# A change to a kernel

A Trainium2 kernel in Tile. Each change is traced through the code before it is run; then its result is given, and at the end why.

## The inputs

From the reference program:

~~~python
D_MODEL = 2048
BATCH = 1
SEQ = 256
DEPTH = 1
FOX_HEADS = 8
FOX_HD = 128
FOX_WIDTH = FOX_HEADS * FOX_HD
Q_BLOCK = 128
MLSTM_HEADS = 4
MLSTM_DQK = 128
MLSTM_DV = 256
MLSTM_QK_WIDTH = MLSTM_HEADS * MLSTM_DQK
MLSTM_V_WIDTH = MLSTM_HEADS * MLSTM_DV
MLSTM_CHUNK = 64
D_FF = 5632
CONV_W = 3
EPS = 1e-6
OFF_FQ = 0
OFF_FK = OFF_FQ + FOX_WIDTH
OFF_FV = OFF_FK + FOX_WIDTH
OFF_FF = OFF_FV + FOX_WIDTH
OFF_MQ = OFF_FF + FOX_HEADS
OFF_MK = OFF_MQ + MLSTM_QK_WIDTH
OFF_MV = OFF_MK + MLSTM_QK_WIDTH
OFF_MO = OFF_MV + MLSTM_V_WIDTH
OFF_MI = OFF_MO + MLSTM_V_WIDTH
OFF_MF = OFF_MI + MLSTM_HEADS
OFF_GA = OFF_MF + MLSTM_HEADS
OFF_GM = OFF_GA + D_MODEL
D_IN = OFF_GM + D_MODEL
kernel_name = "hybrid_fox_mlstm_convffn"
_drawn_inputs = setup_inputs
def setup_inputs(seed: int = 0) -> dict:
    key = jax.random.key(seed)
    ks = jax.random.split(key, 20)
    nrm = lambda k, shape, s: jax.random.normal(k, shape, jnp.float32) * s
    L = DEPTH
    return {
        "x": nrm(ks[0], (BATCH, SEQ, D_MODEL), 1.0),
        "norm1_g": 1.0 + nrm(ks[1], (L, D_MODEL), 0.1),
        "w_in": nrm(ks[2], (L, D_MODEL, D_IN), D_MODEL ** -0.5),
        "fox_f_bias": jnp.linspace(1.0, 4.0, FOX_HEADS, dtype=jnp.float32)[None] + nrm(ks[3], (L, FOX_HEADS), 0.1),
        "q_norm_g": 1.0 + nrm(ks[4], (L, FOX_HD), 0.1),
        "k_norm_g": 1.0 + nrm(ks[5], (L, FOX_HD), 0.1),
        "m_i_bias": nrm(ks[6], (L, MLSTM_HEADS), 0.1),
        "m_f_bias": jnp.linspace(3.0, 6.0, MLSTM_HEADS, dtype=jnp.float32)[None] + nrm(ks[7], (L, MLSTM_HEADS), 0.1),
        "m_norm_g": 1.0 + nrm(ks[8], (L, MLSTM_HEADS, MLSTM_DV), 0.1),
        "w_proj_a": nrm(ks[9], (L, FOX_WIDTH, D_MODEL), FOX_WIDTH ** -0.5),
        "w_proj_m": nrm(ks[10], (L, MLSTM_V_WIDTH, D_MODEL), MLSTM_V_WIDTH ** -0.5),
        "w_out": nrm(ks[11], (L, D_MODEL, D_MODEL), D_MODEL ** -0.5),
        "norm2_g": 1.0 + nrm(ks[12], (L, D_MODEL), 0.1),
        "w_up": nrm(ks[13], (L, D_MODEL, 2 * D_FF), D_MODEL ** -0.5),
        "conv_w": nrm(ks[14], (L, CONV_W, 2 * D_FF), CONV_W ** -0.5),
        "conv_b": nrm(ks[15], (L, 2 * D_FF), 0.02),
        "w_down": nrm(ks[16], (L, D_FF, D_MODEL), D_FF ** -0.5),
    }
def setup_inputs(seed=0):
    import zlib
    import numpy as np
    out = dict(_drawn_inputs(seed))
    spreads = {}
    factors = {'q_norm_g': 3.284, 'k_norm_g': 2.945, 'm_i_bias': 200.0, 'conv_b': 4.05}
    for name, (base, spread) in spreads.items():
        noise = np.random.default_rng([zlib.crc32(name.encode()), seed]).standard_normal(out[name].shape)
        drawn = base * np.exp(spread * noise) if base else spread * noise
        out[name] = __import__('jax').numpy.asarray(drawn.astype(out[name].dtype))
    for name, factor in factors.items():
        out[name] = (out[name] * factor).astype(out[name].dtype)
    return out
~~~

## The kernel

This version passes the check below. Parts that the changes do not touch are left out, as marked.

~~~python
from contextlib import ExitStack
import numpy as np
import concourse.bass as bass
import concourse.tile as tile
from concourse import mybir
from concourse._compat import with_exitstack
from concourse.masks import make_causal_mask, make_identity, make_upper_triangular
F32 = mybir.dt.float32
F32R = mybir.dt.float32r
BF16 = mybir.dt.bfloat16
AF = mybir.ActivationFunctionType
ALU = mybir.AluOpType
AX = mybir.AxisListType
P = 128
D = 2048
S = 256
KD = D // P
FH, FD = 8, 128
MH, MDK, MDV = 4, 128, 256
FOXW = FH * FD
MW = MH * MDV
DFF = 5632
NF = DFF // P
EPS = 1e-6
# ... lines 25 to 30 stand in the diff
CST = C_CONV + 2 * NF * 4
@with_exitstack
def trunk(ctx: ExitStack, tc: tile.TileContext, a):
    nc = tc.nc
    const = ctx.enter_context(tc.tile_pool(name="const", bufs=1))
    wpool = ctx.enter_context(tc.tile_pool(name="wpool", bufs=3))
    big = ctx.enter_context(tc.tile_pool(name="big", bufs=1))
    work = ctx.enter_context(tc.tile_pool(name="work", bufs=2))
    dram = ctx.enter_context(tc.tile_pool(name="dram", bufs=1, space=bass.MemoryType.DRAM))
    psacc = ctx.enter_context(tc.tile_pool(name="psacc", bufs=4, space=bass.MemoryType.PSUM))
    psaux = ctx.enter_context(tc.tile_pool(name="psaux", bufs=4, space=bass.MemoryType.PSUM))
    def acc_tile(name):
# ... lines 43 to 75 stand in the diff
        nc.sync.dma_start(raws[i][:, c], src[:, c])
    def split_sub(j):
        if j >= len(subs_of) or j in subs:
            return
# ... lines 80 to 92 stand in the diff
                src.rearrange("p (i c) -> p i c", i=2), ALU.subtract,
            )
        elif kind == "b21":
            src = raw[:, 1536:]
            nc.vector.tensor_tensor(sums[:, 1024:1536], raw[:, 1024:1536], sums[:, :512], ALU.subtract)
        elif kind == "t13":
            src = sums[:, :1024]
            nc.vector.tensor_tensor(sums[:, 1536:], raw[:, 1536:], sums[:, 1024:1536], ALU.subtract)
        else:
            src = sums[:, 1024:]
        wh = wpool.tile([P, 1024], F32R, tag="wh", bufs=3, name=f"wh{j}")
        wl = wpool.tile([P, 1024], F32R, tag="wl", bufs=3, name=f"wl{j}")
        nc.scalar.activation(wh[:, :n], src, AF.Copy)
        nc.vector.tensor_tensor(wl[:, :n], src, wh[:, :n].bitcast(F32), ALU.subtract)
        subs[j] = (wh[:, :n], wl[:, :n])
    state = {"sub": 0}
    def next_sub(ahead=2):
        j = state["sub"]
        state["sub"] = j + 1
        i = subs_of[j][0]
        for c in range(i, i + 3):
            load_chunk(c)
        for q in range(j, j + ahead):
            split_sub(q)
        return subs.pop(j)
    tasks = []
    def run_tasks(n):
        for _ in range(min(n, len(tasks))):
            tasks.pop(0)()
    def put(hi, lo, src, scale=None):
        if scale is None:
            nc.scalar.activation(hi, src, AF.Copy)
            nc.vector.tensor_tensor(lo, src, hi.bitcast(F32), ALU.subtract)
        else:
            nc.scalar.activation(hi, src, AF.Copy, scale=scale)
# ... lines 128 to 136 stand in the diff
        for tok in range(2):
            t = slice(tok * P, (tok + 1) * P)
            for o, w in zip(outs[tok], wh):
                mm(o, act[k][:, 1, t], w, first, False)
            for o, w in zip(outs[tok], wh):
                mm(o, act[k][:, 0, t], w, False, False)
            for o, w in zip(outs[tok], wl):
                mm(o, act[k][:, 0, t], w, False, last)
    def block_b(name, act, n_k, n, k0=0, per_chunk=1, pool=acc_tile):
        outs = [[pool(f"{name}_{tok}")[:, :n]] for tok in range(2)]
        for k in range(0, n_k, 2):
            wh, wl = next_sub()
            for q in range(2):
                ws = slice(q * n, (q + 1) * n)
                product_b(
                    outs, act, k0 + k + q, [wh[:, ws]], [wl[:, ws]],
                    k + q == 0, k + q == n_k - 1,
                )
            if k % 4 == 2:
                run_tasks(per_chunk)
        return [o[0] for o in outs]
    def products_a(z, act, ks, wh, wl, first, last):
        for q, k in enumerate(ks):
# ... lines 160 to 172 stand in the diff
        nc.vector.tensor_tensor(t, t, z[:, :S], ALU.add)
        return t
# ... lines 175 to 184 stand in the diff
    nc.vector.memset(warm, 0.0)
    ps_warm = aux_tile("ps_warm")
    for _ in range(9):
        nc.tensor.matmul(ps_warm, warm[:, :P], warm, start=True, stop=True)
    first = small("first", [P, 1], 1)
    nc.vector.memset(first, 0.0)
    nc.scalar.activation(first, first, AF.Square)
    ident = const.tile([P, P], F32, name="ident")
    make_identity(nc, ident)
# ... lines 194 to 211 left out
    for i in range(3):
        nc.gpsimd.affine_select(
            out=sel, in_=sel, compare_op=ALU.not_equal, fill=1.0, base=-32 * i,
            pattern=[[-1, FH], [0, P]], channel_multiplier=1,
# ... lines 216 to 228 left out
    rb = const.tile([P, S], F32, name="rb")
    r1, r2 = const.tile([P, 2], F32, name="r1"), const.tile([P, 2], F32, name="r2")
    def add_square(x, first):
        if first:
            nc.scalar.activation(sq, x, AF.Square)
            return
        t = scratch("t2", [P, S], tag="u1k", bufs=5)
        nc.scalar.activation(t, x, AF.Square)
        nc.gpsimd.tensor_tensor(sq, sq, t, ALU.add)
    def norm(r):
        ps = aux_tile("ps_norm")
        for tok in range(2):
            mm(ps[:, tok : tok + 1], sq[:, tok * P : (tok + 1) * P], ones[:, :1], True, True)
        v = small("v", [P, 2], 1)
        rsqrt_mean(r, ps[:, :2], D, v)
    def as_rows(r):
        dg = scratch("dg", [P, S], tag="u1k", bufs=5)
        for tok in range(2):
            nc.vector.tensor_scalar_mul(dg[:, tok * P : (tok + 1) * P], ident, r[:, tok : tok + 1])
# ... lines 248 to 254 stand in the diff
            r = r1[:, tok : tok + 1]
            if c0:
                nc.vector.scalar_tensor_tensor(
                    out=g16[:, tok, :], in0=z[tok][:, :NG], scalar=r, in1=rows, op0=ALU.mult,
                    op1=ALU.add,
                )
            nc.scalar.activation(og[:, tok, at : at + n - c0], z[tok][:, c0:n], AF.Sigmoid, scale=r)
    z = [[acc_tile(f"mog{c}_{tok}")[:, :n] for c, n in enumerate(MOG[:2])] for tok in range(2)]
    for k in range(KD):
# ... lines 264 to 274 stand in the diff
    at4 = const.tile([P, 2, MH], F32, name="at4")
    em = const.tile([P, 2, MH], F32, name="em")
    logf = const.tile([P, 2, 12], F32, name="logf")
    Fs = const.tile([P, 2, 12], F32, name="Fs")
    aT, rowM = small("aT", [MH, S], 1), small("rowM", [MH, S], 1)
    def gates_a():
        x = g16[:, :, :12]
        e, u, l, c = (small(n, [P, 2, 12], 1) for n in ("ge", "gu", "gl", "gc"))
        nc.vector.scalar_tensor_tensor(
            out=c, in0=x, scalar=-1.0, in1=x, op0=ALU.mult, op1=ALU.min
# ... lines 285 to 288 left out
        nc.vector.scalar_tensor_tensor(
            out=c, in0=u, scalar=-1.0, in1=e, op0=ALU.add, op1=ALU.subtract
# ... lines 291 to 297 left out
    def gates_b():
        ps = aux_tile("ps_F")
# ... lines 300 to 311 left out
        psn, psa = aux_tile("ps_nF"), aux_tile("ps_a")
        for tok in range(2):
            t = slice(tok * P, (tok + 1) * P)
            mm(psn[: 3 * 32, t], parts[:, tok].rearrange("p i h -> p (i h)"), ident, True, True)
            mm(psa[:MH, t], at4[:, tok, :], ident, True, True)
# ... lines 317 to 319 left out
    def gates_c():
        ps = aux_tile("ps_M")
        for tok in range(2):
            mm(ps[:, tok * MH : (tok + 1) * MH], rowM[:, tok * P : (tok + 1) * P],
               ident[:MH, :MH], True, True)
        bf16_parts([MT[32 * i : 32 * i + MH, :] for i in range(3)], rowM)
        m = small("m", [P, 2, MH], 1)
        nc.vector.tensor_tensor(
            m, Fs[:, :, FH:12], ps[:, : 2 * MH].rearrange("p (t h) -> p t h", h=MH), ALU.add
# ... lines 329 to 335 stand in the diff
    mv = big.tile([P, 2, MH, MDV + 2], F32, tag="mv", name="mv")
    nc.gpsimd.memset(mv[:, :, :, MDV:], 1.0)
    def transpose4(src, name):
        ps = aux_tile(name)
        for i in range(4):
            nc.tensor.transpose(ps[:, i * P : (i + 1) * P], src[:, i * P : (i + 1) * P], ident)
# ... lines 342 to 357 stand in the diff
                c.unsqueeze(2).to_broadcast([P, 4, FD]), ALU.mult,
            )
            def finish(tok=tok, qn=qn):
                ps = transpose4(qn, f"ps_{name}{b}{tok}")
                g = cst[:, gcol : gcol + 1]
                out = dst[:, 4 * b : 4 * b + 4, tok * P : (tok + 1) * P]
# ... lines 364 to 379 stand in the diff
        for q0, n, o in ((0, P, 0), (P, S, P)):
            out = ps[:, o : o + n]
            mm(out, qT[:, h, q0 : q0 + P], kT[:, h, :n], True, False)
            mm(out, sel[:, h, :], nFT[:, :n], False, False)
            mm(ps[:, o + q0 : o + q0 + P], identb, mask_qk, False, True)
        live["s", h] = ps
    def fox1(h):
        ps = live.pop(("s", h))
        p = scratch("p", [P, 512])
        nm, sm = small("nm", [P, 2]), small("sm", [P, 2])
        for i, sl in enumerate((slice(0, P), slice(P, P + S))):
            nc.vector.tensor_reduce(nm[:, i : i + 1], ps[:, sl], AX.X, ALU.max, negate=True)
            nc.scalar.activation(
                p[:, sl], ps[:, sl], AF.Exp, bias=nm[:, i : i + 1], accum_out=sm[:, i : i + 1]
            )
        nc.vector.reciprocal(sm, sm)
        for i, sl in enumerate((slice(0, P), slice(P, P + S))):
            nc.vector.tensor_scalar_mul(p[:, sl], p[:, sl], sm[:, i : i + 1])
        live["p", h] = p
    def fox2(h):
        p = live.pop(("p", h))
        ps = aux_tile(f"ps_t{h}")
        for i in range(3):
            nc.tensor.transpose(ps[:, i * P : (i + 1) * P], p[:, i * P : (i + 1) * P], ident)
        pT = scratch("pT", [P, 512])
        nc.vector.tensor_copy(pT[:, P : 2 * P], ps[:, P : 2 * P])
        nc.vector.tensor_copy(pT[:, 0:P], ps[:, 0:P])
        nc.vector.tensor_copy(pT[:, 2 * P : 3 * P], ps[:, 2 * P : 3 * P])
        live["pT", h] = pT
    def fox3(h):
        pT = live.pop(("pT", h))
        ps = aux_tile(f"ps_o{h}")
# ... lines 412 to 418 stand in the diff
                if 0 <= t - i < n:
                    tasks.append(lambda f=stages[i], h=t - i: f(h))
# ... lines 421 to 436 stand in the diff
        for s0, n, o in ((0, S, 0), (P, P, S)):
            mm(ps[:, o : o + n], mkT[:, h, s0 : s0 + P], mqT[:, h, s0 : s0 + n], True, True)
            mm(pm[:, o : o + n], sel[:, h, :], MT[:, s0 : s0 + n], True, False)
            mm(pm[:, o : o + P], identb, mask_st, False, True)
        live["ks", h] = (ps, pm)
    def ml1(h):
        ps, pm = live.pop(("ks", h))
        w = scratch("wt", [P, 512])
        for i, sl in enumerate((slice(0, S), slice(S, S + P))):
            nc.scalar.activation(
                w[:, sl], pm[:, sl], AF.Exp, bias=at4[:, i, h : h + 1], scale=-1.0
            )
        nc.vector.tensor_tensor(w[:, : S + P], w[:, : S + P], ps[:, : S + P], ALU.mult)
        live["wt", h] = w
    def ml2(h):
        w = live.pop(("wt", h))
        n = MDV + 2
# ... lines 454 to 458 left out
    def ml3(h):
# ... lines 460 to 462 left out
        for tok in range(2):
# ... lines 464 to 471 left out
        for tok in range(2):
            t = slice(tok, tok + 1)
            junk = junk_tile(MDV)
# ... lines 475 to 477 left out
        rsqrt_mean(c, ss, MDV, v)
        nc.vector.tensor_tensor(c, c, dn, ALU.mult)
        for tok in range(2):
            nc.vector.scalar_tensor_tensor(
                out=mo[:, tok * MDV : (tok + 1) * MDV], in0=out[tok][:, :MDV],
                scalar=c[:, tok : tok + 1], in1=og[:, tok, h * MDV : (h + 1) * MDV],
                op0=ALU.mult, op1=ALU.mult,
            )
        live["mo", h] = mo
    def ml4(h):
        mo = live.pop(("mo", h))
        ps = aux_tile(f"ps_mt{h}")
        for tok in range(2):
            for i in range(2):
                nc.tensor.transpose(
                    ps[:, i * S + tok * P : i * S + (tok + 1) * P],
# ... lines 494 to 567 stand in the diff
        nc.gpsimd.memset(u[:, :2], 0.0)
    def up_evac(f, z):
        u = ubuf[f % 3]
        t = halves_added(z)
        nc.vector.tensor_tensor(u[:, 2:], t, rb, ALU.mult)
        w = [cst[:, C_CONV + 4 * f + i : C_CONV + 4 * f + i + 1] for i in range(4)]
        t = scratch("t", [P, S], tag="u1k", bufs=5)
        nc.scalar.activation(t, u[:, 2:], AF.Identity, scale=w[2], bias=w[3])
        for i in (1, 0):
            nc.vector.scalar_tensor_tensor(
# ... lines 578 to 590 stand in the diff
                nc.scalar.activation(sg, t, AF.Silu)
        if j % 2 == 0:
            gv = scratch("gv", [P, 512])
        nc.vector.tensor_tensor(gv[:, (j % 2) * S : (j % 2 + 1) * S], sg, t, ALU.mult)
# ... lines 595 to 692 stand in the diff
def _blocks(w, n, kt=4):
    k, cols = w.shape
    w = w.reshape(k // (kt * P), kt, P, cols // n, n).transpose(3, 0, 2, 1, 4)
    return np.ascontiguousarray(w).reshape(-1, P, kt * n)
def _pairs(w):
    k, n = w.shape
    w = w.reshape(k // (2 * P), 2, P, n // 1024, 2, 512)[:, :, :, :, ::-1]
    return np.ascontiguousarray(w.transpose(3, 0, 2, 1, 4, 5)).reshape(-1, P, 2048)
def _layout(i):
    w_in = np.asarray(i["w_in"])[0]
    o = np.cumsum([0, FOXW, FOXW, FOXW, FH, MH * MDK, MH * MDK, MW, MW, MH, MH, D, D])
    part = [w_in[:, o[n] : o[n + 1]] for n in range(12)]
    fq, fk, fv, ff, mq, mk, mv, mo, mi, mf, ga, gm = part
    mog = np.concatenate([ff, mf, mi, mo], axis=1)
    x = np.asarray(i["x"])[0]
    kp = lambda v: np.asarray(v).reshape(-1, P).T
    w_up = np.asarray(i["w_up"])[0]
    halves = lambda w: np.stack(
        [w[..., :DFF].reshape(*w.shape[:-1], NF, P), w[..., DFF:].reshape(*w.shape[:-1], NF, P)],
        axis=-2,
    ).reshape(*w.shape[:-1], 2 * DFF)
    conv = np.concatenate([np.asarray(i["conv_w"])[0], np.asarray(i["conv_b"])], axis=0)
    conv = halves(conv).reshape(4, 2 * NF, P).transpose(2, 1, 0).reshape(P, -1)
    cst = np.concatenate(
        [kp(i["norm1_g"]), kp(i["norm2_g"]), kp(i["q_norm_g"]), kp(i["k_norm_g"]),
         kp(i["m_norm_g"]), conv], axis=1
    )
    rows = np.concatenate(
        [np.asarray(i[n]).reshape(1, -1) for n in ("fox_f_bias", "m_f_bias", "m_i_bias")],
        axis=1,
    )
    return {
        "x": x,
        "xT": x.reshape(S, KD, P).transpose(2, 1, 0),
        "cst": cst,
        "rows": rows,
        "w_mog0": _blocks(mog[:, : MOG[0] + MOG[1]], MOG[0] + MOG[1], kt=2),
        "w_mog1": _blocks(mog[:, MOG[0] + MOG[1] :], MOG[2]),
# ... lines 731 to 739 stand in the diff
def kernel(**inputs):
    import concourse.bacc as bacc
    from concourse.bass_utils import run_bass_kernel_spmd
    nc = bacc.Bacc("TRN2", target_bir_lowering=False, num_devices=1)
    arrays, aps = {}, {}
    for name, v in _layout(inputs).items():
        v = np.ascontiguousarray(v)
        arrays[f"in_{name}"] = v
        aps[name] = nc.dram_tensor(
            f"in_{name}", v.shape, mybir.dt.from_np(v.dtype), kind="ExternalInput"
        ).ap()
    aps["out"] = nc.dram_tensor("out_y", (S, D), F32, kind="ExternalOutput").ap()
# ... lines 752 to 754 left out
    return np.ascontiguousarray(r.results[0]["out_y"]).reshape(1, S, D)
~~~

## The check

Each version is built for the chip and then run in the instruction-level simulator with its race detector on. The run must end, and the outputs must be finite and agree with the reference within bounds. A version can fail by a data race, a semaphore race, a deadlock, NaN or inf, wrong values, a read of memory that it has not written, or a refusal by the build. The simulator fills memory that was never written with NaN and refuses most reads of bytes that still belong to an earlier tile. Tile gives a tile its slot at its first write; tiles of one tag take their slots in the order in which the code first writes them, while other ready work may be reordered; a deadlock over slots is found when the kernel is built.

## Change 1, to the kernel above

~~~diff
--- before.py
+++ after.py
@@ -25,6 +25,9 @@
 BIG = 1e30
 NG = 16
 MOG = (348, 346, 346)
+PLAIN = "p" * 8
+G_PAIRS = "pSpSpSpp"
+WO_PAIRS = "pSpSpppp"
 Y_PAIRS = "ppp" + "Sp" * 7 + "S" + "pppp"
 N_S = Y_PAIRS.count("S")
 C_G1, C_G2, C_QG, C_KG, C_MG, C_CONV = 0, 16, 32, 33, 34, 42
@@ -43,33 +46,43 @@
         return psacc.tile([P, 512], F32, tag="acc", name=name)
     def aux_tile(name):
         return psaux.tile([P, 512], F32, tag="aux", name=name)
+    def a8(name, shape, dtype=F32):
+        return big.tile([P, *shape], dtype, tag="a8", bufs=15, name=name)
     def scratch(name, shape, tag="w2k", bufs=4):
         return work.tile(shape, F32, tag=tag, bufs=bufs, name=name)
     def junk_tile(n):
-        return work.tile([P, MDV], BF16, tag="junk", bufs=1, name="junk")[:, :n]
+        return work.tile([P, 512], BF16, tag="junk", bufs=1, name="junk")[:, :n]
     def small(name, shape, bufs=4):
         return work.tile(shape, F32, tag=f"s_{name}", bufs=bufs, name=name)
     chunks, subs_of = [], []
     def add_chunk(ap, n, pieces=("whole", "whole")):
         subs_of.extend((len(chunks), i, kind) for i, kind in enumerate(pieces))
-        chunks.append((ap, n))
+        chunks.append((ap, n, ap.tensor.name))
     def add_b(ap, n):
         for i in range(ap.shape[0]):
             add_chunk(ap[i], 4 * n)
     for i in range(8):
         add_chunk(a["w_mog0"][i], 2 * (MOG[0] + MOG[1]))
     add_b(a["w_mog1"], MOG[2])
-    for name in ("w_fox", "w_mqk", "w_mv", "w_g", "w_p", "w_out", "w_up"):
+    def add_pairs(ap, patterns):
+        for i, kind in enumerate("".join(patterns)):
+            pieces = ("b", "b21", "t13", "t24") if kind == "S" else ("whole", "whole")
+            add_chunk(ap[i], 2048, pieces)
+    for name in ("w_fox", "w_mqk", "w_mv"):
         add_b(a[name], 512)
-    for i in range(a["w_dn"].shape[0]):
-        kind = Y_PAIRS[i % len(Y_PAIRS)]
-        add_chunk(a["w_dn"][i], 2048, ("b", "b21", "t13", "t24") if kind == "S" else ("whole", "whole"))
-    raws, subs = {}, {}
+    add_pairs(a["w_g"], [PLAIN] + [G_PAIRS] * 3)
+    add_b(a["w_p"], 512)
+    add_pairs(a["w_out"], [WO_PAIRS] * 2)
+    n = len(subs_of)
+    add_b(a["w_up"], 512)
+    subs_of[n + 1], subs_of[n + 2] = subs_of[n + 2], subs_of[n + 1]
+    add_pairs(a["w_dn"], [Y_PAIRS] * 2)
+    raws, subs, s_tiles = {}, {}, {"of": None}
     n_chunk = len(chunks)
     def load_chunk(i, part=None):
         if i >= n_chunk or (i in raws and part != 1):
             return
-        src, n = chunks[i]
+        src, n, _ = chunks[i]
         if i not in raws:
             raws[i] = wpool.tile([P, 2048], F32, tag="raw", bufs=3, name=f"raw{i}")
         c = slice(0, n) if part is None else slice(part * n // 2, (part + 1) * n // 2)
@@ -80,13 +93,17 @@
         i, s, kind = subs_of[j]
         load_chunk(i)
         if j < KD:
-            put(hT[j][:, 0, :], hT[j][:, 1, :], xT[:, j, :], cst[:, C_G1 + j : C_G1 + j + 1])
+            put(hT[j][:, 0, :], hT[j][:, 1, :], xT[j], cst[:, C_G1 + j : C_G1 + j + 1])
         n = 512 if kind == "b21" else chunks[i][1] // 2
-        raw = raws[i]
+        raw, sums = raws[i], s_tiles.get("sums")
         if kind == "whole":
             src = raw[:, s * n : (s + 1) * n]
         elif kind == "b":
             src = raw[:, 512:1536]
+            if s_tiles["of"] != chunks[i][2]:
+                s_tiles["of"] = chunks[i][2]
+                s_tiles["sums"] = a8(f"sums{i}", [2048])
+            sums = s_tiles["sums"]
             nc.vector.tensor_tensor(
                 sums[:, :1024].rearrange("p (i c) -> p i c", i=2),
                 raw[:, :512].unsqueeze(1).to_broadcast([P, 2, 512]),
@@ -128,9 +145,24 @@
             nc.vector.scalar_tensor_tensor(
                 out=lo, in0=src, scalar=scale, in1=hi.bitcast(F32), op0=ALU.mult, op1=ALU.subtract
             )
-    def operand(name):
-        ts = [big.tile([P, 4, 2, S], F32R, tag="a8", bufs=8, name=f"{name}{i}") for i in range(4)]
-        return [ts[k // 4][:, k % 4] for k in range(KD)]
+    def operand(name, n=KD):
+        ts = [a8(f"{name}{i}", [4, 2, S], F32R) for i in range((n + 3) // 4)]
+        return [ts[k // 4][:, k % 4] for k in range(n)], [
+            ts[m // 2][:, 2 * (m % 2) : 2 * (m % 2) + 2] for m in range(n // 2)
+        ]
+    def put_pair(pair, src):
+        put(pair[:, :, 0, :], pair[:, :, 1, :], src.rearrange("p (k s) -> p k s", k=2))
+    def put_sums(src, dst, keep):
+        a11, a21, a12, a22 = (src[:, i * P : (i + 1) * P] for i in range(4))
+        n = 4 if keep else 3
+        sv = scratch("sv", [P, n * P])
+        s2, s3, s4 = (sv[:, i * P : (i + 1) * P] for i in range(3))
+        s1 = sv[:, 3 * P :] if keep else a21
+        nc.vector.tensor_tensor(s3, a21, a11, ALU.subtract)
+        nc.vector.tensor_tensor(s1, a21, a22, ALU.add)
+        nc.vector.tensor_tensor(s2, s1, a11, ALU.subtract)
+        nc.vector.tensor_tensor(s4, a12, s2, ALU.subtract)
+        put(dst[0], dst[1], sv)
     def mm(out, lhsT, rhs, start, stop):
         nc.tensor.matmul(out, lhsT, rhs, start=start, stop=stop)
     def product_b(outs, act, k, wh, wl, first, last):
@@ -160,13 +192,87 @@
             ws = slice(q * P, (q + 1) * P)
             mm(z, wh[:, ws], act[k].rearrange("p l s -> p (l s)"), first and q == 0, False)
             mm(z[:, :S], wl[:, ws], act[k][:, 0, :], False, last and q == len(ks) - 1)
-    def block_a(name, act, tasks_per_sub=1):
-        z = acc_tile(name)
+    def half_a(z, act, s, tasks_per_sub=1):
+        wh, wl = next_sub()
+        products_a(z, act, range(8 * s, 8 * s + 8), wh, wl, s == 0, s == 1)
+        run_tasks(tasks_per_sub)
+    def block_a(name, act, pool=acc_tile):
+        z = pool(name)
         for s in range(2):
-            wh, wl = next_sub()
-            products_a(z, act, range(8 * s, 8 * s + 8), wh, wl, s == 0, s == 1)
-            run_tasks(tasks_per_sub)
+            half_a(z, act, s)
         return z
+    def s_block(name, pairs, s_ops, pattern, pools, dst, add=True, per_piece=0):
+        q = [[pools[0](f"{name}q{tok}{h}") for h in range(2)] for tok in range(2)]
+        ps, late, left = {}, [], pattern.count("S")
+        n_s = left
+        def prod(out, x, w, c, first, last):
+            wh, wl = w[0][:, c * 512 : (c + 1) * 512], w[1][:, c * 512 : (c + 1) * 512]
+            mm(out, x[1], wh, first, False)
+            mm(out, x[0], wh, False, False)
+            mm(out, x[0], wl, False, last)
+        def piece():
+            w = next_sub(3)
+            for _ in range(min(2, len(late))):
+                late.pop(0)()
+            run_tasks(per_piece)
+            return w
+        def tt(o, x, y):
+            late.append(lambda: nc.vector.tensor_tensor(o, x, y, ALU.add))
+        for m, kind in enumerate(pattern):
+            def op(i, tok):
+                t = slice(tok * P, (tok + 1) * P)
+                return pairs[m][:, i, 0, t], pairs[m][:, i, 1, t]
+            if kind == "p":
+                last = m == len(pattern) - 1
+                ws = [piece(), piece()] if last else []
+                todo = (
+                    [(i, tok, h) for h in range(2) for tok in range(2) for i in range(2)] if last
+                    else [(i, tok, h) for i in range(2) for h in range(2) for tok in range(2)]
+                )
+                for i, tok, h in todo:
+                    if i == len(ws):
+                        ws.append(piece())
+                    prod(q[tok][h], op(i, tok), ws[i], 1 - h, m == 0 and i == 0, last and i == 1)
+                continue
+            first, last = left == n_s, left == 1
+            left -= 1
+            if first:
+                ps = {i: pools[1](f"{name}p{i}") for i in (1, 5, 7, 6)}
+            s1, s2, s3, s4 = s_ops[m]
+            w = piece()
+            prod(ps[1], op(0, 0), w, 0, first, last)
+            prod(q[0][1], s4, w, 1, False, False)
+            prod(q[0][0], op(1, 0), piece(), 0, False, False)
+            w = piece()
+            prod(ps[5], s1, w, 0, first, last)
+            prod(ps[7], s3, w, 1, first, last)
+            w = piece()
+            prod(ps[6], s2, w, 0, first, last)
+            prod(q[1][0], op(1, 1), w, 1, False, False)
+            if not last:
+                continue
+            c11, c12, c21, c22 = (dst(tok, h) for tok in range(2) for h in range(2))
+            u2 = scratch("u2", [P, 512])
+            if add:
+                u3 = scratch("u3", [P, 512])
+                late.append(lambda: nc.scalar.activation(u2, ps[1], AF.Copy))
+                tt(c11, c11, ps[1])
+                tt(u2, u2, ps[6])
+                tt(u3, u2, ps[7])
+                tt(u2, u2, ps[5])
+                tt(c21, c21, u3)
+                tt(u3, u3, ps[5])
+                tt(c12, c12, u2)
+                tt(c22, c22, u3)
+            else:
+                late.append(lambda: nc.scalar.activation(c11, ps[1], AF.Copy))
+                tt(u2, c11, ps[6])
+                tt(c21, u2, ps[7])
+                tt(c12, u2, ps[5])
+                tt(c22, c21, ps[5])
+        for f in late:
+            f()
+        return q
     def halves_added(z):
         t = scratch("sum", [P, S], tag="u1k", bufs=5)
         nc.scalar.activation(t, z[:, S:], AF.Copy)
@@ -175,10 +281,13 @@
     cst = const.tile([P, CST], F32, name="cst")
     rows = const.tile([P, NG], F32, name="rows")
     nc.scalar.dma_start(cst[:, :C_CONV], a["cst"][:, :C_CONV])
-    xT = big.tile([P, KD, S], F32, tag="r16", bufs=3, name="xT")
-    hT = operand("hT")
+    xts = [a8(f"xT{i}", [8, S]) for i in range(2)]
+    xT = [xts[k // 8][:, k % 8] for k in range(KD)]
+    hT, _ = operand("hT")
     for i in range(8):
-        nc.sync.dma_start(xT[:, 2 * i : 2 * i + 2, :], a["xT"][:, 2 * i : 2 * i + 2, :])
+        nc.sync.dma_start(
+            xts[i // 4][:, 2 * (i % 4) : 2 * (i % 4) + 2, :], a["xT"][:, 2 * i : 2 * i + 2, :]
+        )
         load_chunk(i, 0)
         load_chunk(i, 1)
     warm = scratch("warm", [P, 512]).bitcast(BF16)[:, :512]
@@ -248,7 +357,7 @@
         ps = aux_tile("ps_rb")
         mm(ps[:, :S], ones, dg, True, True)
         nc.scalar.activation(rb, ps[:, :S], AF.Copy)
-    og = big.tile([P, 2, MW], F32, tag="og", name="og")
+    og = a8("og", [2, MW])
     g16 = const.tile([P, 2, NG], F32, name="g16")
     def gate_evac(z, n, at, c0):
         for tok in range(2):
@@ -264,11 +373,34 @@
         wh, wl = next_sub()
         cols = [slice(0, MOG[0]), slice(MOG[0], MOG[0] + MOG[1])]
         product_b(z, hT, k, [wh[:, c] for c in cols], [wl[:, c] for c in cols], k == 0, k == KD - 1)
-        add_square(xT[:, k, :], k == 0)
+        add_square(xT[k], k == 0)
     nc.gpsimd.dma_start(rows, a["rows"].partition_broadcast(P))
     nc.gpsimd.dma_start(cst[:, C_CONV:], a["cst"][:, C_CONV:])
+    hN, hN_pairs = operand("hN")
+    g_sums = [m for m, kind in enumerate(G_PAIRS) if kind == "S"]
+    g_ops = {}
+    def normalised(m):
+        v = scratch("hv", [P, 512])
+        for i in range(2):
+            k = 2 * m + i
+            nc.vector.scalar_tensor_tensor(
+                out=v[:, i * S : (i + 1) * S], in0=xT[k], scalar=cst[:, C_G1 + k : C_G1 + k + 1],
+                in1=rb, op0=ALU.mult, op1=ALU.mult,
+            )
+        put_pair(hN_pairs[m], v)
+        if m in g_sums:
+            i = g_sums.index(m)
+            if i % 2 == 0:
+                g_ops["tile"] = a8(f"gs{i}", [2, 2, 512], F32R)
+            t = g_ops["tile"][:, i % 2]
+            put_sums(v, (t[:, 0], t[:, 1]), True)
+            g_ops[m] = [
+                (t[:, 0, c * P : (c + 1) * P], t[:, 1, c * P : (c + 1) * P]) for c in (3, 0, 1, 2)
+            ]
     tasks.extend([lambda: norm(r1), lambda: as_rows(r1)])
-    z2 = block_b("mog2", hT, KD, MOG[2], pool=aux_tile)
+    tasks.extend([lambda m=m: normalised(m) for m in range(KD // 2)])
+    z2 = block_b("mog2", hT, KD, MOG[2], per_chunk=2, pool=aux_tile)
+    run_tasks(len(tasks))
     gate_evac([x[0] for x in z], MOG[0], 0, NG)
     gate_evac([x[1] for x in z], MOG[1], MOG[0] - NG, 0)
     gate_evac(z2, MOG[2], MOG[0] + MOG[1] - NG, 0)
@@ -329,7 +461,6 @@
         )
         nc.scalar.activation(em, m, AF.Exp, scale=-1.0)
     tasks.extend([gates_a, gates_b, gates_c])
-    a8 = lambda name, shape: big.tile([P, *shape], F32, tag="a8", bufs=8, name=name)
     qT, kT, fv = a8("qT", [FH, S]), a8("kT", [FH, S]), a8("fv", [2, FOXW])
     mqkT = a8("mqkT", [2, MH, S])
     mqT, mkT = mqkT[:, 0], mqkT[:, 1]
@@ -342,16 +473,14 @@
         return ps.rearrange("p (i s) -> p i s", i=4)
     def qk_evac(z, dst, b, gcol, scale, name):
         for tok in range(2):
-            r = r1[:, tok : tok + 1]
             ss, v, c = (small(n, [P, 4]) for n in ("qss", "qv", "qc"))
             for i in range(4):
                 junk = junk_tile(P)
                 nc.scalar.activation(
-                    junk, z[tok][:, i * P : (i + 1) * P], AF.Square, scale=r,
+                    junk, z[tok][:, i * P : (i + 1) * P], AF.Square,
                     accum_out=ss[:, i : i + 1],
                 )
             rsqrt_mean(c, ss, FD, v)
-            nc.vector.tensor_scalar_mul(c, c, r)
             qn = scratch("qn", [P, 512])
             nc.vector.tensor_tensor(
                 qn.rearrange("p (i d) -> p i d", i=4), z[tok].rearrange("p (i d) -> p i d", i=4),
@@ -364,16 +493,16 @@
                 nc.vector.tensor_scalar(out, ps, g, scale, ALU.mult, ALU.mult)
             tasks.append(finish)
     for b in range(2):
-        qk_evac(block_b(f"fq{b}", hT, KD, 512), qT, b, C_QG, FD**-0.5, "q")
+        qk_evac(block_b(f"fq{b}", hN, KD, 512), qT, b, C_QG, FD**-0.5, "q")
     for b in range(2):
-        qk_evac(block_b(f"fk{b}", hT, KD, 512), kT, b, C_KG, 1.0, "k")
+        qk_evac(block_b(f"fk{b}", hN, KD, 512), kT, b, C_KG, 1.0, "k")
     for b in range(2):
-        z = block_b(f"fv{b}", hT, KD, 512)
+        z = block_b(f"fv{b}", hN, KD, 512)
         for tok in range(2):
             nc.scalar.activation(
-                fv[:, tok, b * 512 : (b + 1) * 512], z[tok], AF.Copy, scale=r1[:, tok : tok + 1]
-            )
-    amT = big.tile([P, 16, S], F32, tag="r16", bufs=3, name="amT")
+                fv[:, tok, b * 512 : (b + 1) * 512], z[tok], AF.Copy
+            )
+    am, _ = operand("am")
     live = {}
     def fox0(h):
         ps = aux_tile(f"ps_s{h}")
@@ -412,7 +541,7 @@
         e = slice(h * FD, (h + 1) * FD)
         mm(ps[:, :S], fv[:, 0, e], pT[:, :S], True, False)
         mm(ps[:, P:S], fv[:, 1, e], pT[:, S : S + P], False, True)
-        nc.scalar.activation(amT[:, h, :], ps[:, :S], AF.Copy)
+        put(am[h][:, 0, :], am[h][:, 1, :], ps[:, :S])
     def pipelined(stages, n):
         for t in range(n + len(stages) - 1):
             for i in range(len(stages) - 1, -1, -1):
@@ -421,16 +550,18 @@
     pipelined((fox0, fox1, fox2, fox3), FH)
     for dst, scale, name in ((mqT, MDK**-0.5, "mq"), (mkT, 1.0, "mk")):
         for h in range(MH):
-            t = halves_added(block_a(f"{name}{h}", hT))
+            z = block_a(f"{name}{h}", hN)
+            t = scratch("sum", [P, S], tag="u1k", bufs=5)
+            nc.scalar.activation(t, z[:, S:], AF.Copy, scale=scale)
             nc.vector.scalar_tensor_tensor(
-                out=dst[:, h, :], in0=t, scalar=scale, in1=rb, op0=ALU.mult, op1=ALU.mult
+                out=dst[:, h, :], in0=z[:, :S], scalar=scale, in1=t, op0=ALU.mult, op1=ALU.add
             )
     for b in range(2):
-        z = block_b(f"mv{b}", hT, KD, 512, per_chunk=2)
+        z = block_b(f"mv{b}", hN, KD, 512, per_chunk=2)
         for tok in range(2):
             nc.scalar.activation(
                 mv[:, tok, 2 * b : 2 * b + 2, :MDV],
-                z[tok].rearrange("p (h e) -> p h e", h=2), AF.Copy, scale=r1[:, tok : tok + 1],
+                z[tok].rearrange("p (h e) -> p h e", h=2), AF.Copy,
             )
     def ml0(h):
         ps, pm = aux_tile(f"ps_ks{h}"), aux_tile(f"ps_km{h}")
@@ -494,74 +625,106 @@
                     mo[:, tok * MDV + i * P : tok * MDV + (i + 1) * P], ident,
                 )
         for i in range(2):
-            c = C_MG + 2 * h + i
-            nc.scalar.activation(
-                amT[:, FH + 2 * h + i, :], ps[:, i * S : (i + 1) * S], AF.Copy,
-                scale=cst[:, c : c + 1],
-            )
+            c, k = C_MG + 2 * h + i, FH + 2 * h + i
+            put(am[k][:, 0, :], am[k][:, 1, :], ps[:, i * S : (i + 1) * S], cst[:, c : c + 1])
     pipelined((ml0, ml1, ml2, ml3, ml4), MH)
     gates = []
-    for g in range(2):
-        gt = big.tile([P, KD, S], F32, tag="r16", bufs=3, name=f"gate{g}")
-        for j in range(KD):
-            t = halves_added(block_a(f"g{g}{j}", hT))
-            nc.vector.tensor_tensor(gt[:, j, :], t, rb, ALU.mult)
+    for b in range(4):
+        gt = a8(f"gate{b}", [2, 1024])
+        pools = (acc_tile, aux_tile) if b % 2 == 0 else (aux_tile, acc_tile)
+        dst = lambda tok, h, gt=gt: gt[:, tok, h * 512 : (h + 1) * 512]
+        q = s_block(f"g{b}", hN_pairs, g_ops, G_PAIRS if b else PLAIN, pools, dst, False, 2)
+        if b == 0:
+            run_tasks(len(tasks))
+        for h in range(2):
+            for tok in range(2):
+                v, z = dst(tok, h), q[tok][h]
+                if b:
+                    nc.vector.tensor_tensor(v, v, z, ALU.add)
+                nc.scalar.activation(v, v if b else z, AF.Sigmoid)
         gates.append(gt)
-    run_tasks(len(tasks))
-    am = operand("am")
-    for k in range(16):
-        put(am[k][:, 0, :], am[k][:, 1, :], amT[:, k, :])
-    for g in range(2):
-        for j in range(0, KD, 4):
-            v = gates[g][:, j : j + 4, :]
-            nc.scalar.activation(v, v, AF.Sigmoid)
-    mT = operand("mT")
-    for j in range(KD):
-        ms = []
+    mT, mT_pairs = operand("mT")
+    wo_sums = [m for m, kind in enumerate(WO_PAIRS) if kind == "S"]
+    wo_tile = a8("ws", [len(wo_sums), 2, 3 * P], F32R)
+    wo_ops = {}
+    def merged_pair(m, ms):
+        ps = aux_tile(f"ps_m{m}")
+        for i in range(2):
+            for tok in range(2):
+                c = (2 * m + i) % 4 * P
+                nc.tensor.transpose(
+                    ps[:, i * S + tok * P : i * S + (tok + 1) * P], ms[tok][:, c : c + P], ident
+                )
+        if m not in wo_sums:
+            put_pair(mT_pairs[m], ps)
+            return
+        v = scratch("mv", [P, 512])
+        nc.scalar.activation(v, ps, AF.Copy)
+        t = wo_tile[:, wo_sums.index(m)]
+        put_sums(v, (t[:, 0], t[:, 1]), False)
+        put_pair(mT_pairs[m], v)
+        wo_ops[m] = [(mT_pairs[m][:, 0, 0, P:], mT_pairs[m][:, 0, 1, P:])] + [
+            (t[:, 0, c * P : (c + 1) * P], t[:, 1, c * P : (c + 1) * P]) for c in range(3)
+        ]
+    for b in range(4):
+        if b % 2 == 0:
+            mg = a8(f"mg{b}", [2, 2, 512])
+        ms = [mg[:, b % 2, tok] for tok in range(2)]
+        c = slice(b % 2 * 512, (b % 2 + 1) * 512)
         for g in range(2):
-            z = acc_tile(f"p{g}{j}")
-            wh, wl = next_sub()
-            products_a(z, am, range(8 * g, 8 * g + 8), wh, wl, True, True)
-            t = halves_added(z)
-            nc.vector.tensor_tensor(t, t, gates[g][:, j, :], ALU.mult)
-            ms.append(t)
-        nc.gpsimd.tensor_tensor(ms[0], ms[0], ms[1], ALU.add)
-        put(mT[j][:, 0, :], mT[j][:, 1, :], ms[0])
-    x2 = big.tile([P, 2, D], F32, tag="r16", bufs=3, name="x2")
+            z = block_b(f"p{g}{b}", am, 8, 512, k0=8 * g)
+            for tok in range(2):
+                gt = gates[2 * g + b // 2][:, tok, c]
+                if g == 0:
+                    nc.vector.tensor_tensor(ms[tok], z[tok], gt, ALU.mult)
+                else:
+                    t = scratch("mt", [P, 512])
+                    nc.vector.tensor_tensor(t, z[tok], gt, ALU.mult)
+                    nc.vector.tensor_tensor(ms[tok], ms[tok], t, ALU.add)
+        tasks.extend([lambda m=m, ms=ms: merged_pair(m, ms) for m in (2 * b, 2 * b + 1)])
+    x2 = [a8(f"x2{tok}", [D]) for tok in range(2)]
     xs = dram.tile([P, 2, D], F32, name="xs")
     for tok in range(2):
-        nc.gpsimd.dma_start(x2[:, tok, :], a["x"][tok * P : (tok + 1) * P, :])
-    h2 = operand("h2")
+        nc.gpsimd.dma_start(x2[tok], a["x"][tok * P : (tok + 1) * P, :])
+    h2, _ = operand("h2")
     ss2 = const.tile([P, 2, 4], F32, name="ss2")
     def transposed(k):
-        ps = aux_tile(f"ps_h{k}")
+        ps = (aux_tile if k < KD // 2 else acc_tile)(f"ps_h{k}")
         for i in range(2):
             for tok in range(2):
                 nc.tensor.transpose(
                     ps[:, i * S + tok * P : i * S + (tok + 1) * P],
-                    x2[:, tok, (k + i) * P : (k + i + 1) * P], ident,
+                    x2[tok][:, (k + i) * P : (k + i + 1) * P], ident,
                 )
         for i in range(2):
             c = C_G2 + k + i
             put(h2[k + i][:, 0, :], h2[k + i][:, 1, :], ps[:, i * S : (i + 1) * S], cst[:, c : c + 1])
-    for b in range(4):
-        z = block_b(f"wo{b}", mT, KD, 512)
-        cols = slice(b * 512, (b + 1) * 512)
-        for tok in range(2):
-            v = x2[:, tok, cols]
-            nc.vector.tensor_tensor(v, v, z[tok], ALU.add)
-            junk = work.tile([P, 512], BF16, tag="junk2", bufs=1, name="junk2")
-            nc.scalar.activation(junk, v, AF.Square, accum_out=ss2[:, tok, b : b + 1])
-        nc.gpsimd.dma_start(xs[:, :, cols], x2[:, :, cols])
-        tasks.extend([lambda k=4 * b: transposed(k), lambda k=4 * b + 2: transposed(k)])
+    for b in range(2):
+        pools = (aux_tile, acc_tile) if b == 0 else (acc_tile, aux_tile)
+        dst = lambda tok, h, b=b: x2[tok][:, b * 1024 + h * 512 : b * 1024 + (h + 1) * 512]
+        if b == 1:
+            late_tasks = list(tasks)
+            tasks.clear()
+        q = s_block(f"wo{b}", mT_pairs, wo_ops, WO_PAIRS, pools, dst, True, 1 - b)
+        if b == 1:
+            for f in late_tasks:
+                f()
+        for h in range(2):
+            for tok in range(2):
+                v = dst(tok, h)
+                nc.vector.tensor_tensor(v, v, q[tok][h], ALU.add)
+                junk = junk_tile(512)
+                c = 2 * b + h
+                nc.scalar.activation(junk, v, AF.Square, accum_out=ss2[:, tok, c : c + 1])
+        for tok in range(2):
+            c = slice(b * 1024, (b + 1) * 1024)
+            nc.gpsimd.dma_start(xs[:, tok, c], x2[tok][:, c])
+        tasks.extend([lambda k=k: transposed(k) for k in range(8 * b, 8 * b + 8, 2)])
     def norm2():
         ss, v = small("ss", [P, 2], 1), small("v", [P, 2], 1)
         nc.vector.tensor_reduce(ss, ss2, AX.X, ALU.add)
         rsqrt_mean(r2, ss, D, v)
-    g_pairs = []
-    for n, tag, bufs in ((2, "a8", 8),) * 4 + ((4, "r16", 3),) * 3 + ((2, "og", 1),):
-        t = big.tile([P, n, 2, 512], F32R, tag=tag, bufs=bufs, name=f"ghl{len(g_pairs)}")
-        g_pairs += [t[:, i] for i in range(n)]
+    g_tiles, g_pairs = operand("ghl", NF)
     s_dram = dram.tile([P, N_S * 6 * P], F32R, name="s_dram")
     ubuf = [const.tile([P, S + 2], F32, name=f"u{i}") for i in range(3)]
     for u in ubuf:
@@ -578,13 +741,16 @@
                 out=t, in0=u[:, i : i + S], scalar=w[i], in1=t, op0=ALU.mult, op1=ALU.add
             )
         return t
-    ups = [block_a("up0", h2, 2)]
+    ups = [aux_tile(f"up{i}") for i in range(2)]
+    half_a(ups[0], h2, 0, 2)
     tasks.extend([norm2, lambda: as_rows(r2)])
-    ups.append(block_a("up1", h2))
+    half_a(ups[1], h2, 0, 2)
+    half_a(ups[0], h2, 1)
+    half_a(ups[1], h2, 1)
     n_s = 0
     for j in range(NF):
         for i in range(2):
-            z = ups[i] if j == 0 else block_a(f"up{2 * j + i}", h2)
+            z = ups[i] if j == 0 else block_a(f"up{2 * j + i}", h2, aux_tile)
             t = up_evac(2 * j + i, z)
             if i == 0:
                 sg = scratch("sg", [P, S], tag="u1k", bufs=5)
@@ -595,98 +761,35 @@
         if j % 2 == 0:
             continue
         m = j // 2
-        a11, a21, a12, a22 = (gv[:, i * P : (i + 1) * P] for i in range(4))
         if Y_PAIRS[m] == "S":
-            sv = scratch("sv", [P, 3 * P])
-            s2, s3, s4 = (sv[:, i * P : (i + 1) * P] for i in range(3))
-            nc.vector.tensor_tensor(s3, a21, a11, ALU.subtract)
-            nc.vector.tensor_tensor(a21, a21, a22, ALU.add)
-            nc.vector.tensor_tensor(s2, a21, a11, ALU.subtract)
-            nc.vector.tensor_tensor(s4, a12, s2, ALU.subtract)
             se = big.tile([P, 2, 3 * P], F32R, tag="mv", name=f"se{m}")
-            put(se[:, 0], se[:, 1], sv)
+            put_sums(gv, (se[:, 0], se[:, 1]), False)
             nc.gpsimd.dma_start(
                 s_dram[:, n_s * 6 * P : (n_s + 1) * 6 * P], se.rearrange("p l c -> p (l c)")
             )
             n_s += 1
-        put(g_pairs[m][:, 0], g_pairs[m][:, 1], gv)
-    sums = a8("sums", [2048])
-    s_blocks = []
+        put_pair(g_pairs[m], gv)
+    blocks = []
     for i in range(N_S * 6 // 16):
-        t = big.tile([P, 16 * P], F32R, tag="a8", bufs=8, name=f"s_ops{i}")
+        t = a8(f"s_ops{i}", [16 * P], F32R)
         nc.gpsimd.dma_start(t, s_dram[:, i * 16 * P : (i + 1) * 16 * P])
-        s_blocks += [t[:, q * P : (q + 1) * P] for q in range(16)]
-    def prod(out, x, wh, wl, first, last):
-        hi, lo = x
-        mm(out, lo, wh, first, False)
-        mm(out, hi, wh, False, False)
-        mm(out, hi, wl, False, last)
+        blocks += [t[:, q * P : (q + 1) * P] for q in range(16)]
+    y_ops = {}
+    for i, m in enumerate(m for m, kind in enumerate(Y_PAIRS) if kind == "S"):
+        g = g_pairs[m]
+        y_ops[m] = [(g[:, 0, 0, P:], g[:, 0, 1, P:])] + [
+            (blocks[6 * i + c], blocks[6 * i + 3 + c]) for c in range(3)
+        ]
     for b in range(2):
-        pools = (aux_tile, acc_tile) if b == 0 else (acc_tile, aux_tile)
-        q = [[pools[0](f"q{b}{tok}{h}") for h in range(2)] for tok in range(2)]
-        ps = {}
+        pools = (acc_tile, aux_tile) if b == 0 else (aux_tile, acc_tile)
         xr = big.tile([P, 2, 1024], F32, tag="mv", name=f"xr{b}")
         c0 = b * 1024
         nc.gpsimd.dma_start(xr, xs[:, :, c0 : c0 + 1024])
-        left = N_S
-        for m, kind in enumerate(Y_PAIRS):
-            def op(i, tok):
-                c = slice(i * S + tok * P, i * S + (tok + 1) * P)
-                return g_pairs[m][:, 0, c], g_pairs[m][:, 1, c]
-            first, last = m == 0, m == len(Y_PAIRS) - 1
-            if kind == "p":
-                ws = []
-                for i in range(2):
-                    wh, wl = next_sub(3)
-                    ws.append((wh, wl))
-                    if last:
-                        continue
-                    for h in range(2):
-                        c = slice((1 - h) * 512, (2 - h) * 512)
-                        for tok in range(2):
-                            prod(q[tok][h], op(i, tok), wh[:, c], wl[:, c], first and i == 0, False)
-                if last:
-                    for tok in range(2):
-                        for h in range(2):
-                            c = slice((1 - h) * 512, (2 - h) * 512)
-                            for i in range(2):
-                                wh, wl = ws[i]
-                                prod(q[tok][h], op(i, tok), wh[:, c], wl[:, c], False, i == 1)
-                continue
-            first, last = left == N_S, left == 1
-            if first:
-                ps = {i: pools[1](f"p{b}{i}") for i in (1, 5, 7, 6)}
-            n = N_S - left
-            s2, s3, s4 = ((s_blocks[6 * n + i], s_blocks[6 * n + 3 + i]) for i in range(3))
-            left -= 1
-            def two(todo):
-                wh, wl = next_sub(3)
-                for i, (o, x, f, l) in enumerate(todo):
-                    c = slice(i * 512, (i + 1) * 512)
-                    prod(o, x, wh[:, c], wl[:, c], f, l)
-            two([(ps[1], op(0, 0), first, last), (q[0][1], s4, False, False)])
-            two([(q[0][0], op(1, 0), False, False)])
-            two([(ps[5], op(0, 1), first, last), (ps[7], s3, first, last)])
-            two([(ps[6], s2, first, last), (q[1][0], op(1, 1), False, False)])
-            if not last:
-                continue
-            x11, x12, x21, x22 = (
-                xr[:, tok, h * 512 : (h + 1) * 512] for tok in range(2) for h in range(2)
-            )
-            u2, u3 = scratch("u2", [P, 512]), scratch("u3", [P, 512])
-            add = lambda o, x, y: nc.vector.tensor_tensor(o, x, y, ALU.add)
-            nc.scalar.activation(u2, ps[1], AF.Copy)
-            add(x11, x11, ps[1])
-            add(u2, u2, ps[6])
-            add(u3, u2, ps[7])
-            add(u2, u2, ps[5])
-            add(x12, x12, u2)
-            add(x21, x21, u3)
-            add(u3, u3, ps[5])
-            add(x22, x22, u3)
-        for tok in range(2):
-            for h in range(2):
-                v = xr[:, tok, h * 512 : (h + 1) * 512]
+        dst = lambda tok, h, xr=xr: xr[:, tok, h * 512 : (h + 1) * 512]
+        q = s_block(f"y{b}", g_pairs, y_ops, Y_PAIRS, pools, dst)
+        for h in range(2):
+            for tok in range(2):
+                v = dst(tok, h)
                 nc.vector.tensor_tensor(v, v, q[tok][h], ALU.add)
                 c = c0 + h * 512
                 nc.sync.dma_start(a["out"][tok * P : (tok + 1) * P, c : c + 512], v)
@@ -731,9 +834,9 @@
         "w_fox": _blocks(np.concatenate([fq, fk, fv], axis=1), 512),
         "w_mqk": _blocks(np.concatenate([mq, mk], axis=1), P, kt=KD),
         "w_mv": _blocks(mv, 512),
-        "w_g": _blocks(np.concatenate([ga, gm], axis=1), P, kt=KD),
-        "w_p": _blocks(np.concatenate([i["w_proj_a"][0], i["w_proj_m"][0]], axis=0), P, kt=KD),
-        "w_out": _blocks(np.asarray(i["w_out"])[0], 512),
+        "w_g": _pairs(np.concatenate([ga, gm], axis=1)),
+        "w_p": _blocks(np.concatenate([i["w_proj_a"][0], i["w_proj_m"][0]], axis=0), 512),
+        "w_out": _pairs(np.asarray(i["w_out"])[0]),
         "w_up": _blocks(halves(w_up), P, kt=KD),
         "w_dn": _pairs(np.asarray(i["w_down"])[0]),
     }
~~~

### Trace

**1. Hunks in order.**
- Header: adds `PLAIN`, `G_PAIRS`, `WO_PAIRS`.
- Helpers: adds `a8`, tag "a8" with 15 slots. `junk` widens to 512. Chunks carry a tensor name. `w_g`, `w_out` and `w_dn` become pair chunks. Subs n+1 and n+2 of `w_up` are swapped.
- `split_sub`: `sums` is an a8 tile, one per weight tensor.
- `operand` also returns pair views; `put_pair` and `put_sums` are new.
- `half_a` and `s_block` are new. `s_block` takes four PSUM tiles `q` from `pools[0]`, four `ps` from `pools[1]`, and runs tasks inside `piece`.
- `xT`, `og`, `hN` and gs tiles go to a8. The `normalised` tasks run during mog2.
- q, k, v and mq, mk read `hN`; the r1 scaling disappears. `am` is written directly.
- Gates go through `s_block`, `w_p` through `block_b`, and `merged_pair` tasks write `mT` through aux PSUM.
- `wo` goes through `s_block`; `transposed` picks its pool by k; the up halves are interleaved; y goes through `s_block`.
- Layout: `w_g`, `w_p` and `w_out` are repacked.

**2. SBUF space.** Before: 8 × 8 KiB (a8) + 3 × 16 KiB (r16) + 8 KiB (og) = 120 KiB. After: 15 × 8 KiB = 120 KiB. `junk` plus `junk2` was 512 + 1024 bytes and is now 1024. `ws` is 2·2·384·4 = 6144 bytes and gs is 2·2·512·4 = 8192, so both fit an a8 slot. There is no growth.

**3. Are 15 a8 slots enough over time?** xT 2 + hT 4 + hN 4 + gs 2 + og 1 = 13. After mog2, xT and hT go (7 left), then qT, kT, fv, mqkT and am 4 make exactly 15. In gates g1 to g3: hN 4, gs 2, am 4, gates 4, sums 1 = 15, with og and mqkT gone after `run_tasks(len(tasks))` in b = 0. In the `w_p` phase: am 4, gates 4, mg 2, mT 4, ws 1 = 15, and x2 takes slots as gates 0 and 2 and mg0 finish. In up: h2 4 + ghl 11 = 15. In y: ghl 11, s_ops 3, sums 1 = 15. The SBUF tag fits tightly.

**4. Strassen operands.** `put_sums` with keep false writes s3 = a21−a11 before s1 overwrites a21. `put_pair` then stores s1 at k 0, tokens 128 to 255, which is `[:, 0, 0, P:]`, the first entry of `wo_ops` and `y_ops`. With keep true, `put_pair(hN_pairs[m], v)` comes first and s1 sits in column block 3, matched by `(3, 0, 1, 2)`. The late sums for gates give c21 = ps1+ps6+ps7 and c22 = c21+ps5, the same as the accumulating branch. Values agree.

**5. Sub order of `w_up`.** The swap gives (0,s0), (1,s0), (0,s1), (1,s1), and the four `half_a` calls ask in that order. The load of chunk c+3 is traced before the last split of chunk c, and the raw tag has three slots. That split needs only chunk c, already loaded, and a wh slot freed by the previous sub; it can go ahead of the blocked load, so this is only a delay. `transposed(8)` to `(14)` run in the first two halves, before `h2[8..15]` is read.

**6. PSUM in the gates.** Block g0 takes `q` from acc and has no S, so `pools[1]` stays unused. Its tasks are the remaining mLSTM stages; the printed stages use aux, while the bodies of ml2 and ml3 are largely left out. From g1 on no tasks remain and the pools alternate, each `q` evacuated before its banks return. Nothing stands out in the printed lines.

**7. How many `merged_pair` tasks are left when `wo` starts?** `block_b(f"p{g}{b}", am, 8, 512, k0=8 * g)` has k = 0, 2, 4, 6 and runs one task at k = 2 and one at k = 6.
- b = 0: the list is empty throughout; afterwards m = 0, 1 are appended.
- b = 1: g = 0 runs 0 and 1; afterwards 2, 3 are appended.
- b = 2: 2, 3 run; 4, 5 are appended.
- b = 3: 4, 5 run; 6, 7 are appended.

No `run_tasks(len(tasks))` stands between this loop and `wo0`. So `s_block("wo0", ...)` starts with tasks 6 and 7, with `per_piece = 1 - b = 1`.

**8. Which banks do those two tasks need?** For b = 0, `pools = (aux_tile, acc_tile)`, so the four `q` tiles come from aux. `psaux` has `bufs=4`, and `merged_pair` begins with `ps = aux_tile(f"ps_m{m}")`. The first pair of `WO_PAIRS` is "p" and not last, so `todo` has i outermost:
- i = 0: `i == len(ws)` is true at 0, `piece()` runs, and task 6 first writes ps_m6. Then `prod` with i = 0 first-writes q[0][0], q[1][0], q[0][1], q[1][1]. The fourth can take ps_m6's slot once `put_pair` has read it.
- i = 1, first trip: `len(ws)` is 1, so `piece()` runs task 7, whose transposes first-write ps_m7.

By then all four aux slots belong to `q`.

**9. Can a `q` tile be released before ps_m7 is written?** Each `q[tok][h]` is accumulated through m = 7, the last pair, with stop only at `last and i == 1`; its reader is `nc.vector.tensor_tensor(v, v, q[tok][h], ALU.add)` after the block. The m = 7 products read `pairs[7]`, which is `mT_pairs[7]`. That is written only by `put_pair(mT_pairs[7], ps)` in task 7, from ps_m7. So ps_m7 waits for a `q` slot, the `q` evacuation waits for the m = 7 products, and those wait for ps_m7.

**10. Could reordering save it?** Task 7's transposes depend only on `ms` of b = 3 and could be ready early. But ps_m7 has tag "aux", and tiles of one tag get their first writes in code order: ps_m6, four `q`, ps_m7. It cannot overtake the `q` tiles. Task 6 escapes because it precedes them; task 7 does not. Nor does acc help, since `merged_pair` never uses it.

**11. Contrast and remaining places.** In `wo1` the `q` tiles are acc, per_piece is 0, and `late_tasks` run after the late sums have read the aux `ps` tiles, so `transposed(0..6)` find aux banks. `transposed(8..14)` take acc after `q` is read. For y, pools start with acc and no tasks are passed. These places do not repeat the cycle.

**12. Weighing.** The SBUF budget, sub order and sums hold up. The aux cycle in `wo0` is fixed by slot order and data dependence on every schedule: five simultaneously needed tiles for four slots. No earlier refusal of an operand or shape was found. The forecast is that the build's slot allocation finds a deadlock at ps_m7.

Verdict before the run: it deadlocks (chance of passing: 3 in 100).

### Result

The version deadlocked.

~~~text
DeadlockException: Deadlock detected!
Tile ps_m7_4837 (needed by I-4838, InstMatmult from kernel.py::655) is waiting for a slot of tag 'aux' of pool 'psaux' (bufs=4); all of that tag's slots are held by wo0q00_4797, wo0q01_4798, wo0q10_4799, wo0q11_4800.
Tile wh241_5161 (needed by I-5163, InstActivation from kernel.py::122) is waiting for a slot of tag 'wh' of pool 'wpool' (bufs=3); all of that tag's slots are held by wh236_5056, wh237_5073, wh240_5144.
Tile raw112_5221 (needed by I-5222, InstDMACopy from kernel.py::89) is waiting for a slot of tag 'raw' of pool 'wpool' (bufs=3); all of that tag's slots are held by raw109_5089, raw110_5141, raw111_5181.
If the tiles on a line above must be live at the same time, raise bufs= for their tag or give some of them another tag.
  line 855, in kernel: with tile.TileContext(nc) as tc:
~~~

## Trying a fix

Steps 7 to 10 found this fault: the message's ps_m7 is task 7's tile, and its four holders wo0q00, wo0q01, wo0q10 and wo0q11 are the `q` tiles of `wo0`, filling `bufs=4` of `psaux`. The wh241 and raw112 lines are weight stages queued behind the same standstill.

~~~diff
--- before.py
+++ after.py
@@ -683,4 +683,5 @@
                     nc.vector.tensor_tensor(ms[tok], ms[tok], t, ALU.add)
         tasks.extend([lambda m=m, ms=ms: merged_pair(m, ms) for m in (2 * b, 2 * b + 1)])
+    run_tasks(len(tasks))
     x2 = [a8(f"x2{tok}", [D]) for tok in range(2)]
     xs = dram.tile([P, 2, D], F32, name="xs")
~~~

Tasks 6 and 7 now write ps_m6 and ps_m7 before any `q` tile of `wo0`, and depend on the finished `w_p` results only, so the cycle has no edge left. In a8, mT3 now precedes x2: am 4, gates 4, mg 2, mT 4 and ws 1 make 15, and gates 0 and 2 end with b = 1, leaving room for x2. A later fault in `wo1`, up or y, or wrong values, could still have been hidden; none shows in the printed lines. Chance of passing: 86 in 100.

The patched version passed the check.

The run confirms that issuing tasks 6 and 7 before `wo0` removes the standstill, and that no second fault was hidden from the check; the patched version was not run on a chip. The patch cures the fault. It gives up the intended interleaving of those two tasks with the first pieces of `wo0`, where `per_piece` now finds an empty list. The printed code shows no other place to mend.

## Why change 1 failed

The rule is that a tag's tiles are first written in code order over its `bufs` slots, so a tile that the holders' last products need must be written before they fill the tag. It comes from Tile's stated rules, the code and the message. Before the change, `put(mT[j][:, 0, :], mT[j][:, 1, :], ms[0])` ran directly in the loop, without a queued task or an aux tile, and `wo` accumulated in acc.

On a chip. The build stops while the instructions are being ordered, so no program exists and nothing reaches a chip.

The trace in hindsight. Step 7 decided it, by counting the tasks that outlive the loop, and steps 8 to 10 turned that into a cycle; these steps hold. Step 1 is inexact on two points that do not bear on the failure. `w_dn` does not become pair chunks: it was already packed by `_pairs` and split by `Y_PAIRS` before the change. And mog2's block runs eight of the ten queued tasks, so the last two `normalised` tasks run after it, at `run_tasks(len(tasks))`. Step 6 rests partly on the left-out bodies of ml2 and ml3 and says so. The failing build alone does not settle the a8 budget of step 3, the operands of step 4 or the sub order of step 5. The patched version settles them for this check, with one difference in a8: the last mT tile is now first written before x2.

To carry over. When queued tasks run inside a block that holds every slot of a tag until its end, count which tasks are left at its start, which tag each one writes, and whether the block's last products need their results.
